# A change to a kernel

A Trainium2 kernel in Tile for eight cores. Each change is traced through the code before it is run; then its result is given, and at the end why.

## The inputs

From the reference program:

~~~python
D_MODEL = 1024
BATCH = 1
SEQ = 512
DEPTH = 2
GRID_W = 64
CTX_LEN = 256
HEAD_DIM = 64
N_HEADS_A = 8
N_KV_A = 2
N_HEADS_B = 8
N_HEADS_C = 8
N_KV_C = 2
MIX_WIDTH = HEAD_DIM * (N_HEADS_A + N_HEADS_B + N_HEADS_C)
Q_BLOCK = 128
NB_ROWS = 8
NB_COLS = 16
WINDOW = 128
ROPE_THETA = 10000.0
EPS = 1e-6
IN_SIZES = (
    N_HEADS_A * HEAD_DIM, N_KV_A * HEAD_DIM, N_KV_A * HEAD_DIM,
    N_HEADS_B * HEAD_DIM, N_HEADS_B * HEAD_DIM, N_HEADS_B * HEAD_DIM,
    N_HEADS_C * HEAD_DIM, N_KV_C * HEAD_DIM, N_KV_C * HEAD_DIM,
    MIX_WIDTH,
)
IN_WIDTH = sum(IN_SIZES)
kernel_name = "hybrid_parallel_groups_flow_backbone"
_drawn_inputs = setup_float32
def setup_float32(seed: int = 0) -> dict:
    key = jax.random.key(0)
    ks = jax.random.split(key, 14)
    f32 = jnp.float32
    n_rel = (2 * NB_ROWS - 1, 2 * NB_COLS - 1)
    return {
        "x": jax.random.normal(ks[0], (BATCH, SEQ, D_MODEL), f32),
        "c": jax.random.normal(ks[1], (BATCH, D_MODEL), f32),
        "ctx": jax.random.normal(ks[2], (BATCH, CTX_LEN, D_MODEL), f32),
        "c_ctx": jax.random.normal(ks[3], (D_MODEL,), f32),
        "norm_w": 1.0 + 0.05 * jax.random.normal(ks[4], (DEPTH, D_MODEL), f32),
        "ada_w": jax.random.normal(ks[5], (DEPTH, D_MODEL, 3 * D_MODEL), f32) * D_MODEL ** -0.5,
        "ada_b": 0.02 * jax.random.normal(ks[6], (DEPTH, 3 * D_MODEL), f32),
        "w_in": jax.random.normal(ks[7], (DEPTH, D_MODEL, IN_WIDTH), f32) * D_MODEL ** -0.5,
        "w_out": jax.random.normal(ks[8], (DEPTH, MIX_WIDTH, D_MODEL), f32) * MIX_WIDTH ** -0.5,
        "q_norm_a": 1.0 + 0.05 * jax.random.normal(ks[9], (DEPTH, HEAD_DIM), f32),
        "k_norm_a": 1.0 + 0.05 * jax.random.normal(ks[10], (DEPTH, HEAD_DIM), f32),
        "rpb_b": 0.1 * jax.random.normal(ks[11], (DEPTH, N_HEADS_B) + n_rel, f32),
        "sink_c": 0.5 * jax.random.normal(ks[12], (DEPTH, N_HEADS_C), f32),
        "final_norm_w": 1.0 + 0.05 * jax.random.normal(ks[13], (D_MODEL,), f32),
    }
def setup_float32(seed=0):
    import zlib
    import numpy as np
    out = dict(_drawn_inputs(seed))
    spreads = {}
    factors = {'norm_w': 2.723,
     'ada_b': 2.702,
     'q_norm_a': 8.0,
     'k_norm_a': 8.0,
     'rpb_b': 8.0,
     'sink_c': 64.0}
    for name, (base, spread) in spreads.items():
        noise = np.random.default_rng([zlib.crc32(name.encode()), seed]).standard_normal(out[name].shape)
        drawn = base * np.exp(spread * noise) if base else spread * noise
        out[name] = __import__('jax').numpy.asarray(drawn.astype(out[name].dtype))
    for name, factor in factors.items():
        out[name] = (out[name] * factor).astype(out[name].dtype)
    return out
def setup_inputs():
    return {k: jnp.asarray(v).astype(jnp.bfloat16) for k, v in setup_float32(0).items()}
~~~

## The kernel

This version passes the check below. Parts that the changes do not touch are left out, as marked.

~~~python
import numpy as np
from concourse import mybir
import concourse.bass as bass
A = mybir.AluOpType
F = mybir.ActivationFunctionType
X = mybir.AxisListType.X
bf = mybir.dt.bfloat16
f16 = mybir.dt.float16
f32 = mybir.dt.float32
CORES = ("core_a", "core_b", "hbm")
G8 = [list(range(8))]
NEG = -1.0e30
# ... lines 13 to 21 left out
def _consts():
# ... lines 23 to 39 left out
    S = np.concatenate([-sin, sin], 1).reshape(4, 128, 64).transpose(1, 0, 2)
# ... lines 41 to 59 left out
class Plan:
    LAT = 200.0
    SAME = {"PE": 0.0, "DVE": 130.0, "ACT": 190.0, "POOL": 100.0, "X": 0.0}
# ... lines 63 to 65 left out
    def add(self, eng, dur, fn, r=(), w=(), at=0.0, fill=False):
        if fill:
            self.fills[len(self.tasks)] = dur if eng == "ANY" else {eng: dur}
            dur = 0.0
        self.tasks.append((eng, float(dur), fn, tuple(r), tuple(w), float(at)))
    def run(self):
# ... lines 72 to 74 left out
        for i, (eng, dur, fn, r, w, at) in enumerate(self.tasks):
            for k in r:
                deps[i] |= set(wr.get(k, ())[-1:])
                rd.setdefault(k, []).append(i)
            for k in w:
                deps[i] |= set(wr.get(k, ())[-1:]) | set(rd.get(k, ()))
                wr.setdefault(k, []).append(i)
# ... lines 82 to 84 left out
        for i in range(n):
            for d in deps[i]:
                succ[d].append(i)
# ... lines 88 to 95 left out
        for i, t in enumerate(self.tasks):
            for k in t[3] + t[4]:
                b = _buf(k)
                if b is not None:
                    bufs[i].add(b)
                    users.setdefault(b, []).append(i)
# ... lines 102 to 119 left out
        while left:
            best, seen = None, []
            for i in left:
# ... lines 123 to 129 left out
                seen.append((st, i))
# ... lines 131 to 144 left out
            for b in bufs[i]:
                if b not in alloc:
                    alloc.add(b)
                    order.setdefault(b.tag, []).append(b)
        used = {}
        for i in sorted(self.fills):
            best = None
            for eng, dur in self.fills[i].items():
                need = dur + 100.0 if eng == "POOL" else 0.55 * dur
# ... lines 154 to 164 left out
        for i in sorted(range(n), key=lambda i: (start[i], i)):
            if self.tasks[i][0] == "ANY":
# ... lines 167 to 170 left out
def kernel(tc, ins, outs):
# ... lines 172 to 175 left out
    d_cs = nc.inline_tensor(cs_np.astype(mybir.dt.np(f16)), name="c_cs")
    d_own = nc.inline_tensor(own_np, name="c_own")
    pools = []
    def pool(**kw):
        p = tc.sbuf_pool(**kw)
        pools.append(p)
# ... lines 182 to 190 left out
    V, S, P, T, D = nc.vector, nc.scalar, nc.gpsimd, nc.tensor, nc.sync
    def after(inst, dep):
        tc.add_manual_dep(inst.ins, dep.ins.name, mybir.DependencyInfo(mybir.DependencyClass.Sync, mybir.DependencyReason.DATA), reason="order")
# ... lines 194 to 196 left out
    S.dma_start(out=cc2[:, 0, :], in_=ins["c"][0].rearrange("(p c) -> p c", p=128))
    D.dma_start(out=cc2[:, 1, :], in_=ins["c_ctx"][:].rearrange("(p c) -> p c", p=128))
    xl = cst.tile([96, 1024], bf, name="xl", tag="xl")
    D.dma_start(out=xl[0:64, :], in_=ins["x"][0])
    D.dma_start(out=xl[64:96, :], in_=ins["ctx"][0])
    idb = cst.tile([128, 128], bf, name="idb")
    ada = [cst.tile([128, 8, 384], bf, name="ada0", tag="ada")]
    D.dma_start(out=ada[0][:], in_=ins["ada_w"][0].rearrange("(p c) n -> p c n", p=128))
    S.dma_start(out=idb[:], in_=d_eye[:])
    S.activation(dum[:, 0:1], dum[:, 1:2], F.Tanh)
    nb = cst.tile([28, 128], bf, name="nb")
    D.dma_start(out=nb[0:16, :], in_=ins["norm_w"][:, :].rearrange("l (c p) -> (l c) p", p=128))
    D.dma_start(out=nb[16:22, :], in_=ins["ada_b"][:, :].rearrange("l (j p) -> (l j) p", p=128))
    wqk = cst.tile([128, 2, 2, 64], bf, name="wqk")
    for i, k in enumerate(("q_norm_a", "k_norm_a")):
        P.dma_start(out=wqk[:, :, i, :], in_=ins[k][:, :].rearrange("(o l) d -> o l d", o=1).broadcast_to([128, 2, 64]))
# ... lines 213 to 215 left out
    pid = D.partition_id()
    W = [cst.tile([128, 8, 1024], bf, name=f"W{l}", tag=f"w{l}") for l in range(2)]
    def load_w(l, part):
        src = ins["w_in"][l].rearrange("(c p) n -> p c n", p=128)
        r64 = pid * 64
        offs = [r64 + o for o in (0, 2304, 768, 1280, 1792, 3072, 4096, 3584)]
        return [D.dma_start(out=W[l][:, :, 64 * i:64 * i + 64], in_=src[:, :, bass.ds(offs[i], 64)]) for i in part]
    def load_kv(l):
        src = ins["w_in"][l].rearrange("(c p) n -> p c n", p=128)
        return [D.dma_start(out=W[l][:, :, 512 + 256 * i:768 + 256 * i], in_=src[:, :, o:o + 256]) for i, o in enumerate((512, 2816))]
    TK = cst.tile([96, 2, 2, 64], f32, name="TK")
    load_kv(0)
    for l in range(2):
        D.dma_start(out=stg[0:1, l, 48:513], in_=ins["rpb_b"][l, 0].rearrange("(o d) j -> o (d j)", o=1))
# ... lines 230 to 233 left out
    snk = cst.tile([128, 2], bf, name="snk")
    def loads_after_mod(dep):
        ds = [D.dma_start(out=TK[:, :, 1, :], in_=d_own[bass.ds(pid * 96, 96), :].rearrange("t (q d) -> t q d", q=2))]
        ds += load_w(0, range(4))
        ds.append(D.dma_start(out=d_stg[:, :].rearrange("(o l) j -> o l j", o=1), in_=stg[:]))
        for d in ds:
            after(d, dep)
    def loads_after_hx(dep):
        ds = [D.dma_start(out=cs[:].rearrange("p a b c -> p (a b c)"), in_=d_cs[:])]
# ... lines 243 to 255 stand in the diff
    BT = [cst.tile([128, 14, 64], bf, name=f"BT{l}") for l in range(2)]
    def load_bias(l):
        ds = []
        if l == 1:
            HB.append([cst.tile([128, 14, 64], bf, name=f"HB{l}{q}", tag=("hb1" if q else f"hb0{l}")) for q in range(2)])
        for q in range(2):
            for h in range(2):
                d0 = (1 - h) if q == 0 else h
                v = d_stg[l]
                src = bass.AP(v.tensor, v.offset + 31 * d0, [(1, 64), (31, 14), (1, 64)])
                ds.append(D.dma_start(out=HB[l][q][64 * h:64 * h + 64, :, :], in_=src))
        return ds
    def mask_q(l):
        P.tensor_tensor(HB[l][0][:], HB[l][0][:], mq.unsqueeze(1).broadcast_to([128, 14, 64]), A.add)
# ... lines 270 to 278 stand in the diff
    P.memset(onesb[:], 1.0)
    epsc = cst.tile([128, 1], f32, name="epsc")
    P.memset(epsc[:], 1e-6)
# ... lines 282 to 287 stand in the diff
    idh = cst.tile([128, 128], f16, name="idh")
    nbT = cst.tile([128, 22], f32, name="nbT")
    modall = [cst.tile([128, 8, 3, 2], f32, name=f"modall{l}") for l in range(2)]
    sx = [cst.tile([128, 8, 2], f32, name=f"sx{l}") for l in range(2)]
    def mod_mm(l, pm):
        for j in range(3):
            for c in range(8):
                T.matmul(pm[:, 4 * j:4 * j + 4], lhsT=ada[l][:, c, 128 * j:128 * j + 128], rhs=ch[:, c, :], start=(c == 0), stop=(c == 7))
    def mod_sum(l, pm, m1, m2):
        pmv = pm[:, 0:12].rearrange("p (j e v) -> p j e v", j=3, e=2)
        V.tensor_tensor(m1[:], pmv[:, :, 0, :], nbT[:, 16 + 3 * l:19 + 3 * l].unsqueeze(2).broadcast_to([128, 3, 2]), A.add)
        return V.tensor_tensor(m2[:], pmv[:, :, 1, :], m1[:], A.add)
    def mod_scale(l):
        ma = modall[l][:].rearrange("p r j v -> p (r j) v")
        return V.scalar_tensor_tensor(sx[l][:], ma[:, 8:16, :], 1.0, nbT[:, 8 * l:8 * l + 8].unsqueeze(2).broadcast_to([128, 8, 2]), A.add, A.mult)
    CW = cst.tile([128, 4, 2, 64], f32, name="CW")
    SW = cst.tile([128, 4, 2, 64], f32, name="SW")
    wq32 = cst.tile([128, 2, 2, 64], f32, name="wq32")
    def rope_a(l, E, part):
        if part == 0:
            E.tensor_tensor(CW[:, :, 0, :], cs[:, 0], wq32[:, l, 0, :].unsqueeze(1).broadcast_to([128, 4, 64]), A.mult)
        if part == 1:
            for a, b in ((0, 32), (32, 0)):
                E.tensor_tensor(SW[:, :, 0, a:a + 32], cs[:, 1, :, a:a + 32], wq32[:, l, 0, b:b + 32].unsqueeze(1).broadcast_to([128, 4, 32]), A.mult)
        if part == 2:
            E.tensor_copy(CW[:, :, 1, :], cs[:, 0])
            E.tensor_copy(SW[:, :, 1, :], cs[:, 1])
    def rope_k(l, E):
        E.tensor_tensor(TK[:, 0, 0, :], TK[:, 0, 1, :], wq32[0:96, l, 1, :], A.mult)
        for a, b in ((0, 32), (32, 0)):
            E.tensor_tensor(TK[:, 1, 0, a:a + 32], TK[:, 1, 1, a:a + 32], wq32[0:96, l, 1, b:b + 32], A.mult)
# ... lines 319 to 325 left out
    sd = cst.tile([128, 96], f32, name="sd")
# ... lines 327 to 333 left out
    RX = cst.tile([128, 2, 8, 64], f16, name="RX", tag="stg")
# ... lines 335 to 346 left out
    def bc(ap, shape):
        return ap.broadcast_to(shape)
# ... lines 349 to 353 left out
    def h4(hf):
        return slice(4 * hf, 4 * hf + 4)
    def table(add, func, r, w):
        add("ACT", 1400, lambda: S.activation(dum[:, 0:1], dum[:, 1:2], func), r, w)
    def inv_rms(add, v, r):
        sl = (xx, cx)[v]
        n = sl.stop - sl.start
        pr = psum("one")
        def mm():
            for c in range(8):
                T.matmul(pr()[:, 0:n], lhsT=onesb[:], rhs=sqt[:, c, sl], start=(c == 0), stop=(c == 7))
        add("PE", 300, mm, r, [pr, ("pr", v)])
        add("ACT", 145 + 0.83 * n, lambda: S.activation(sd[:, sl], pr()[:, 0:n], F.Sqrt, bias=epsc[:]), [pr, "sqrt"], [("sd", v)])
        add("DVE", 65 + 6.3 * n, lambda: V.reciprocal(rsb[:, sl], sd[:, sl]), [("sd", v)], [("rs", v)])
    def warm(add, n, r, tag="pp"):
        pw = psum(tag)
        def mm():
            for _ in range(n):
                T.matmul(pw()[:], lhsT=onesb[:], rhs=onesb[:].unsqueeze(1).broadcast_to([128, 4, 128]), start=True, stop=True)
        add("PE", 265 * n, mm, r, [pw])
    def start_plan(cc):
        pl = Plan()
        add = pl.add
# ... lines 377 to 379 left out
        for k, t in (("cc2", 2300), ("idb", 3400), ("ada", 6450), ("nb", 6600), ("xl", 3900), ("wqk", 6600), ("cs", 0)):
            add("X", 0, None, [], [k], at=t)
        add("ACT", 110, lambda: S.activation(sg[:], cc2[:], F.Tanh, scale=0.5), ["cc2"], ["sg"])
        table(add, F.Sqrt, ["sg"], ["sqrt"])
        add("DVE", 85, lambda: V.scalar_tensor_tensor(cf[:], sg[:], 1.0, cc2[:], A.add, A.mult), ["sg", "cc2"], ["cf"])
        add("DVE", 77, lambda: V.tensor_scalar(cf2[:], cf[:], 0.5, 0.0, A.mult, A.add), ["cf"], ["cf2"])
        add("DVE", 77, lambda: V.tensor_copy(ch[:, :, 0:2].rearrange("p c v -> p v c"), cf2[:]), ["cf2"], ["ch0"])
        add("DVE", 85, lambda: V.tensor_tensor(ch[:, :, 2:4].rearrange("p c v -> p v c"), cf2[:], ch[:, :, 0:2].rearrange("p c v -> p v c"), A.subtract), ["ch0"], ["ch"])
        pt = psum("one", bf, [128, 1024])
        add("PE", 20, lambda: T.transpose(pt()[:, 0:22], nb[0:22, :], idb[0:22, 0:22]), ["nb", "idb"], [pt])
        add("DVE", 88, lambda: V.tensor_copy(nbT[:], pt()[:, 0:22]), [pt], ["nbT"])
        pm = psum("one")
        m1, m2 = wrk.tile([128, 3, 2], f32, name="m1", bufs=1), cst.tile([128, 3, 2], f32, name="m2_0")
        add("PE", 620, lambda: mod_mm(0, pm()), ["ada", "ch"], [pm])
        add("DVE", 280, lambda: loads_after_mod(mod_sum(0, pm(), m1, m2)), [pm, "nbT"], ["m2"])
        def send_mod():
            cc.remote_dma_broadcast_einops(modall[0][:], m2[:], remote_sem=cc.sems[0], repeat="R p j v -> S p R j v")
            cc.wait_inc(cc.sems[0], 16, acquire=[modall[0][:]])
        add("POOL", 60, send_mod, ["m2"], ["tm"])
# ... lines 399 to 401 left out
        for hf in range(2):
            def tr(hf=hf):
                for c in range(4):
                    T.transpose(px[hf]()[:, c, :], xl[:, 512 * hf + 128 * c:512 * hf + 128 * c + 128], idb[0:96, 0:96])
            add("PE", 330, tr, ["xl", "idb"], [px[hf]])
            add("ACT", 412, lambda hf=hf: S.activation(sqt[:, h4(hf), :], px[hf]()[:], F.Square, scale=1.0 / 32), [px[hf]], [("sq", hf)])
            add("DVE", 465, lambda hf=hf: V.tensor_copy(XT[:, h4(hf), :], px[hf]()[:]), [px[hf]], [("X", hf), (px[hf], "e")])
        for v in (1, 0):
            inv_rms(add, v, [("sq", 0), ("sq", 1)])
        ma = modall[0][:].rearrange("p r j v -> p (r j) v")
        tmp = sbuf("scr", 3, [128, 8, 96], f32)
        tmp2 = sbuf("scr", 3, [128, 8, 96], f32)
        xs = [("X", 0), ("X", 1)]
        add("DVE", 332, lambda: V.tensor_tensor(tmp()[:, :, cx], XT[:, :, cx], bc(rsb[:, cx].unsqueeze(1), [128, 8, 32]), A.mult), xs + [("rs", 1)], [(tmp, 1)])
        add("DVE", 602, lambda: V.tensor_tensor(tmp()[:, :, xx], XT[:, :, xx], bc(rsb[:, xx].unsqueeze(1), [128, 8, 64]), A.mult), xs + [("rs", 0)], [(tmp, 0)])
        add("DVE", 332, lambda: V.tensor_tensor(tmp2()[:, :, cx], tmp()[:, :, cx], bc(sx[0][:, :, 1:2], [128, 8, 32]), A.mult), [(tmp, 1), "sx"], [(tmp2, 1)])
        add("DVE", 335, lambda: V.tensor_tensor(hTc[:], tmp2()[:, :, cx], bc(ma[:, 0:8, 1:2], [128, 8, 32]), A.add), [(tmp2, 1)], ["hTc"])
        for c in range(8):
            if c < 4:
                add("ACT", 333, lambda c=c: S.activation(hTx[:, c, :], tmp()[:, c, xx], F.Identity, bias=ma[:, c, 0:1], scale=sx[0][:, c, 0:1]), [(tmp, 0), "sx"], [("hTx", c)])
            else:
                add("DVE", 223, lambda c=c: V.tensor_scalar(hTx[:, c, :], tmp()[:, c, xx], sx[0][:, c, 0:1], ma[:, c, 0:1], A.mult, A.add), [(tmp, 0), "sx"], [("hTx", c)])
        def send(i, dst, src):
            cc.remote_dma_broadcast_einops(dst[:], src[:], remote_sem=cc.sems[i], repeat="R p c t -> S p c R t")
            cc.wait_inc(cc.sems[i], 16, acquire=[dst[:]])
        hx = [("hTx", c) for c in range(8)]
        add("POOL", 60, lambda: send(1, HC, hTc), ["hTc"], ["HC"])
# ... lines 429 to 435 stand in the diff
        add("X", 0, None, [], ["tk"], at=10200)
        add("DVE", 260, lambda: rope_k(0, V), ["wq32", "tk"], ["TK"])
        add("DVE", 110, lambda: V.tensor_copy(idh[:], idb[:]), ["idb"] + hx, ["idh"])
        warm(add, 2, [px[1]], "s")
        warm(add, 1, [("pr", 0)], "s")
        warm(add, 9, [("pr", 0), pm], "s")
        return pl
    blk = {}
    def open_block(bufs, sems):
        blk["cm"] = tc.collective(replica_groups=G8, shared_outs=bufs, sems=sems)
# ... lines 446 to 452 stand in the diff
        w = 96 if full else 64
        hc, hx, vgw, late = (3900, 7500, 10800, 15500) if full else (700, 4400, 0, 0)
        qk, sbs = {}, {}
        def project(t, p, a, n, cb=None):
            first = None
            for c in range(8):
                m = T.matmul(p()[:, 0:n], lhsT=ht(t, c), rhs=W[l][:, c, a:a + n], start=(c == 0), stop=(c == 7))
# ... lines 460 to 462 left out
        def kv_own():
# ... lines 464 to 467 left out
            def part(k):
                return pk()[0:96, :].rearrange("p (s k g d) -> p s k g d", s=2, k=2, g=2)[:, :, k]
            scr = sbuf("scr", 3, [96, 3, 2, 2, 64], f32)
            def sbk():
                return scr()[:, 0]
            def m1():
                return scr()[:, 1]
            def m2():
                return scr()[:, 2]
            sq = sbuf("sqk", 1, [96, 2, 64], f32)
            ss = sbuf("ssk", 1, [96, 2], f32)
            rs = sbuf("rsk", 1, [96, 2], f32)
            kst = sbuf("kst", 1, [96, 2, 2, 64], f16)
            vst = sbuf("vst", 1, [96, 2, 2, 64], f16)
            add("PE", 2200, mm, [], [pk])
            add("ACT", 264, lambda: S.copy(sbk(), part(0)), [pk], [(scr, "b"), (pk, "e")])
            add("ACT", 200, lambda: S.activation(sq()[:], sbk()[:, 0], F.Square, scale=0.125), [(scr, "b")], [sq])
# ... lines 485 to 499 stand in the diff
                pt = psum("s", f16, [128, 2, 96])
                def tr(st=st, pt=pt):
                    for g in range(2):
                        T.transpose(pt()[:, g, :], st()[:, g].rearrange("p s d -> p (s d)"), idh[0:96, 0:96])
                def out(g, k, pt, E):
                    E(SKV[:, 4 * g:4 * g + 4, k, :], bc(pt()[:, g, :].unsqueeze(1), [128, 4, 96]))
                add("PE", 150, tr, keys, [pt])
                add("ACT", 371, lambda k=k, pt=pt: out(0, k, pt, S.copy), [pt], [("SKV", k, 0), (pt, "e")])
                add("DVE", 470, lambda k=k, pt=pt: out(1, k, pt, V.tensor_copy), [pt], [("SKV", k, 1), (pt, "e")])
            def send():
                cc = blk["cc"]
                for i, (dst, sl) in enumerate(((RX, xx), (RC, cx))):
                    cc.remote_dma_broadcast_einops(dst[:], SKV[:, :, :, sl], remote_sem=cc.sems[4 - l + i], rearrange="R p S k t -> S p k R t")
                for i, dst in enumerate((RX, RC)):
                    cc.wait_inc(cc.sems[4 - l + i], 16, acquire=[dst[:]])
            add("POOL", 60, send, [("SKV", k, g) for k in range(2) for g in range(2)], ["TKV"])
# ... lines 516 to 522 stand in the diff
                for t in range(6):
                    i = RX[:, 1, 2 * t:2 * t + 2, :] if t < 4 else RC[:, 1, 4 * t - 16:4 * t - 12, :]
                    T.transpose(pt2()[:, t, :], i.rearrange("p r t -> p (r t)"), idh[:])
            def vac(E, t):
                E(V1[l][:, t, 0:2, 0:64], pt2()[:, t, :].rearrange("p t (h d) -> p t h d", h=2))
            add("PE", 420, tr2, ["RKV"], [pt2])
            add("DVE", 470, lambda: vac(V.tensor_copy, slice(0, 3)), [pt2], [("VAC", 0), (pt2, "e")])
# ... lines 530 to 545 left out
        def qk_post(j):
            t0 = 2 * j
            q, sb = qk[j], sbs[j]
            sq = sbuf("sq", 1, [128, 2, 64], f32)
            ss = sbuf("ssa", 3, [128, 2], f32)
            rs = sbuf("rsa", 3, [128, 2], f32)
            m1 = sbuf("rm1", 2, [128, 2, 2, 64], f32)
            both = [(sb, 0), (sb, 1)]
            add("ACT", 200, lambda: S.activation(sq()[:], sb()[:, :, 0, :], F.Square, scale=0.125), both, [sq])
            def red():
                V.tensor_reduce(ss()[:], sq()[:], axis=X, op=A.add)
                V.tensor_scalar(ss()[:], ss()[:], 1e-6, 0.0, A.add, A.add)
            add("DVE", 400, red, [sq], [ss])
            add("POOL", 664, lambda: P.tensor_tensor(rs()[:], ss()[:], mhalf[:, 0:2], A.pow), [ss], [rs])
            if t0 < 4:
                m2 = sbuf("rm2", 2, [128, 2, 2, 64], f32)
                def swap():
                    for a, b in ((0, 32), (32, 0)):
                        P.tensor_tensor(m2()[:].rearrange("p t h d -> p (t h) d")[:, :, a:a + 32],
                                        sb()[:].rearrange("p t h d -> p (t h) d")[:, :, b:b + 32],
                                        SW[:, t0:t0 + 2].rearrange("p t h d -> p (t h) d")[:, :, a:a + 32], A.mult)
                add("POOL", 830, swap, both + ["SW"], [m2])
                add("DVE", 335, lambda: V.tensor_tensor(m1()[:], sb()[:], CW[:, t0:t0 + 2], A.mult), both + ["CW"], [m1])
                add("DVE", 202, lambda: V.tensor_tensor(m1()[:, :, 0, :], m1()[:, :, 0, :], m2()[:, :, 0, :], A.add), [m2], [m1])
                add("POOL", 420, lambda: P.tensor_tensor(q()[:, :, 1, :], m1()[:, :, 1, :], m2()[:, :, 1, :], A.add), [m1, m2], [(q, "C", 0), (q, "C", 1)])
            else:
                add("POOL", 410, lambda: P.tensor_tensor(m1()[:, :, 0, :], sb()[:, :, 0, :], bc(wq32[:, l, 0, :].unsqueeze(1), [128, 2, 64]), A.mult), both, [m1])
            add("DVE", 202, lambda: V.tensor_tensor(q()[:, :, 0, :], m1()[:, :, 0, :], bc(rs()[:].unsqueeze(2), [128, 2, 64]), A.mult), [m1, rs], [(q, "A")])
        def qk_tr(j, nq, b):
# ... lines 575 to 584 left out
            if nq == 1:
                add("ACT", 264, lambda: S.copy(KT[0:64, 2, tk], ptq()[0:64, :]), [ptq], [("KT", 2, j)])
                return
            h = 2 if b else 0
            add("DVE", 198, lambda: V.tensor_scalar(QT[0:64, h, tk], ptq()[0:64, :], 0.125, 0.0, A.mult, A.add), [ptq], [("QT", h, j), (ptq, "e")])
            if b:
                add("ACT", 264, lambda: S.copy(KT[0:64, 2, tk], ptq()[64:128, :]), [ptq], [("KT", 2, j), (ptq, "e")])
            else:
                add("ACT", 264, lambda: S.activation(QT[0:64, 1, tk], ptq()[64:128, :], F.Copy, scale=0.125), [ptq], [("QT", 1, j), (ptq, "e")])
        def v_post(t, p, a):
            add("ACT", 104, lambda: S.copy(V1[l][:, t, 2, 0:64], p()[:, a:a + 64]), [p], [("V", t)])
        def vg(t):
# ... lines 597 to 603 stand in the diff
            return [("QT", h, 0), ("QT", h, 1)]
        def all_k(h):
            return [("KT", h, 0), ("KT", h, 1)]
        def s_ctx(h, t):
            s = psum("s", f32, [128, 2, 256])
            def mm():
                for i in range(2):
                    T.matmul(s()[:, i, :], lhsT=QT[:, h, 128 * (t + i):128 * (t + i) + 128], rhs=KT[:, h, 512:768], start=True, stop=True)
            add("PE", 240, mm, [("QR", h), ("QT", h, t // 2), ("KT", h, 2)], [s])
            add("DVE", 598, lambda: V.tensor_reduce(mc[l][h][:, t:t + 2], s()[:], axis=X, op=A.max, negate=True), [s], [("mc", h, t)])
        def s_pass(h, t):
# ... lines 615 to 617 left out
            def mm():
                q = QT[:, h, 128 * t:128 * t + 128]
                T.matmul(s()[:, 0:n], lhsT=q, rhs=KT[:, h, 128 * lo:128 * hi], start=True, stop=(h == 0))
# ... lines 621 to 628 left out
            add("PE", (240, 260, 460)[h], mm, [("QR", h), ("QT", h, t // 2)] + all_k(h) + (["biasq"] if h == 2 else []), [s])
            add("DVE", 65 + 1.04 * n, lambda: V.tensor_reduce(mt[l][h][:, t:t + 1], s()[:, 0:n], axis=X, op=A.max, negate=True), [s], [("mt", h, t)])
        def rows(h, t0, n, key):
            pr = psum("one")
            def mm():
                for i in range(n):
                    T.matmul(pr()[0:65, 128 * i:128 * i + 128], lhsT=Mz[h][:, t0 + i, :], rhs=idh[:], start=True, stop=True)
            add("PE", 60 * n, mm, [("Mz", h, t0)], [pr])
            add("ACT", 51 + 107 * n, lambda: S.copy(QT[64:65, h, 128 * t0:128 * (t0 + n)], pr()[64:65, 0:128 * n]), [pr], [key])
        def s_end(h):
            r = [("mt", h, t) for t in range(4)] + [("mc", h, 0), ("mc", h, 2)]
            if h == 1:
                add("DVE", 130, lambda: V.scalar_tensor_tensor(Mz[1][:, 0:4, 64], mt[l][1][:, 0:4], nsnk[:, l:l + 1], mc[l][1][:], A.min, A.min), r + ["snk"], [("Mz", h, 0)])
            else:
                add("DVE", 130, lambda: V.tensor_tensor(Mz[h][:, 0:4, 64], mt[l][h][:, 0:4], mc[l][h][:], A.min), r, [("Mz", h, 0)])
            rows(h, 0, 4, ("QR", h))
        def st_pass(h, k, PT):
# ... lines 646 to 649 left out
            def mm():
                T.matmul(s()[:, 0:n], lhsT=KT[:, h, 128 * k:128 * k + 128], rhs=QT[:, h, 128 * lo:128 * hi], start=True, stop=not masked)
# ... lines 652 to 659 left out
            add("PE", 460 if h == 2 and k < 4 else 250, mm, [("QR", h), ("KT", h, k // 2)] + all_q(h) + (["biast"] if h == 2 else []), [s])
            add("ACT", 51 + 0.83 * n, lambda: S.activation(PT()[:, k, 128 * lo:128 * hi], s()[:, 0:n], F.Exp), [s], [(PT, k)])
# ... lines 662 to 664 left out
        def normalise(h, y):
            rec = sbuf("rec", 3, [128, 2, 3], f32)
            yg = sbuf("yg", 2, [128, 2, 3, 64], f32)
            if h == 1:
                es = sbuf("es", 2, [128, 2, 3], f32)
                es1.append(es)
                dn = sbuf("dn", 2, [128, 2, 3], f32)
                add("ACT", 190, lambda: S.activation(es()[:, :, 0:2], Mz[1][:, 0:4, 64].rearrange("p (a b) -> p a b", a=2), F.Exp, bias=sinkf[:, l:l + 1]), [("Mz", 1, 0), "snk"], [(es, 0)])
                if full:
                    add("ACT", 190, lambda: S.activation(es()[:, :, 2], Mz[1][:, 4:6, 64], F.Exp, bias=sinkf[:, l:l + 1]), [("Mz", 1, 4), "snk"], [(es, 1)])
                add("DVE", 75, lambda: V.scalar_tensor_tensor(dn()[:, :, 0:nb], es()[:, :, 0:nb], 2.0, y()[:, :, :, 64], A.mult, A.add), [y, (es, 0), (es, 1)], [dn])
                add("DVE", 100, lambda: V.reciprocal(rec()[:, :, 0:nb], dn()[:, :, 0:nb]), [dn], [rec])
            else:
                add("DVE", 100, lambda: V.reciprocal(rec()[:, :, 0:nb], y()[:, :, :, 64]), [y], [rec])
            add("DVE", 65 + 67 * nt, lambda: V.tensor_tensor(yg()[:, :, 0:nb, :], y()[:, :, :, 0:64], gt[:, :, 0:nb, 64 * h:64 * h + 64], A.mult), [y] + [("gt", t) for t in range(nt)], [yg])
            for a in range(2):
                add("DVE", 65 + 67 * nb, lambda a=a: V.tensor_tensor(U16[:, a, 0:nb, h, :], yg()[:, a, 0:nb, :], bc(rec()[:, a, 0:nb].unsqueeze(2), [128, nb, 64]), A.mult), [yg, rec], [("U", h, a)])
# ... lines 682 to 688 left out
        def ctx_scores(h, PC):
            s = psum("s", f32, [128, 2, 256])
            def mm1():
                for t in range(2):
                    T.matmul(s()[:, t, :], lhsT=QT[:, h, 512 + 128 * t:640 + 128 * t], rhs=KT[:, h, 512:768], start=True, stop=True)
# ... lines 694 to 699 left out
            add("PE", 240, mm1, [("QRc", h), ("QT", h, 2), ("KT", h, 2)], [s])
            add("DVE", 860 if h == 1 else 598, mx, [s] + (["snk"] if h == 1 else []), [("Mz", h, 4)])
            rows(h, 4, 2, ("QRc", h))
            s2 = psum("st", f32, [128, 2, 256])
            def mm2():
                for i in range(2):
                    T.matmul(s2()[:, i, :], lhsT=KT[:, h, 512 + 128 * i:640 + 128 * i], rhs=QT[:, h, 512:768], start=True, stop=True)
            add("PE", 240, mm2, [("QRc", h), ("QT", h, 2), ("KT", h, 2)], [s2])
            add("ACT", 478, lambda: S.activation(PC()[:], s2()[:], F.Exp), [s2], [PC])
# ... lines 709 to 714 left out
        def send_u(h):
# ... lines 716 to 725 left out
                    add("DVE", 65 + 2.1 * w, lambda pu=pu: V.tensor_copy(SU[h][:, 4:8, 0:w], pu()[:, :, 0:w]), [pu], [("SU", h, 1)])
# ... lines 727 to 730 left out
            add("POOL", 60, send, [("SU", h, 0), ("SU", h, 1)], [("TU", h)])
            add("X", 1300, None, [("TU", h)], [("RU", h)])
        po = [psum("pp", f32, [128, 4, 96] if full else None) for _ in range(2 if full else 1)]
        def out_mm(h, hf, start, stop):
            i = (0, 2, 1)[h]
            def mm():
                if full:
                    for c in range(4):
                        n = 512 * hf + 128 * c
                        for d in range(4):
                            T.matmul(po[hf]()[:, c, :], lhsT=WO[0][:, i, d, n:n + 128], rhs=RU[h][:, d, :], start=(start and c == 0 and d == 0), stop=(stop and c == 3 and d == 3))
                else:
                    for d in range(4):
                        for k in range(2):
                            T.matmul(po[0]()[64 * k:64 * k + 64, :], lhsT=RU[h][:, d, 0:64], rhs=WOg[:, i, d, 512 * k:512 * k + 512], start=False, stop=(stop and d == 3))
            add("PE", 700 if full else 1080, mm, [("RU", h), "wo"] + ([] if full else [("wg", i, k, d) for d in range(4) for k in range(2)]), [po[hf]])
        if not full:
            add("POOL", 1400, lambda: P.memset(QT[64:65, :, 0:512], 0.0), [], [("QR", h) for h in range(3)])
        kv_own()
        if full:
            add("X", 0, None, [], ["cs"], at=7900)
# ... lines 752 to 758 stand in the diff
        for t in (4, 5, 0, 1, 2, 3):
            p = psum("pp")
            nq = 2 if full or t < 4 else 1
            a, n = (0, 256) if nq == 2 else (192, 128)
            add("PE", 4.15 * n, lambda t=t, p=p, a=a, n=n: project(t, p, a, n, on_first if t == 4 else None), [("ht", t)], [p])
            qk_evac(t, p, nq)
# ... lines 765 to 768 left out
        if full:
            add("X", 0, None, [], ["hb0"], at=12600)
            add("X", 0, None, [], ["hb1_"], at=13900)
            add("POOL", 1830, lambda: mask_q(0), ["hb0"], ["biasq"])
            add("POOL", 1830, lambda: mask_t(0), ["hb1_"], ["biast"])
# ... lines 774 to 778 left out
        if full:
            def sinks():
                V.tensor_scalar(nsnk[:], snk[:], -1.0, 0.0, A.mult, A.add)
                V.tensor_copy(sinkf[:], snk[:])
            add("X", 0, None, [], ["snk0"], at=late)
            add("DVE", 130, sinks, ["snk0"], ["snk"])
# ... lines 785 to 803 left out
        if full:
            pm = psum("one")
            m1, m2 = wrk.tile([128, 3, 2], f32, name="m1", bufs=1), cst.tile([128, 3, 2], f32, name="m2_1")
            add("X", 0, None, [], ["ada1"], at=16000)
            add("PE", 750, lambda: mod_mm(1, pm()), ["ada1"], [pm])
            add("DVE", 300, lambda: mod_sum(1, pm(), m1, m2), [pm], ["m2"])
            def send_mod():
                cc = blk["cc"]
                cc.remote_dma_broadcast_einops(modall[1][:], m2[:], remote_sem=cc.sems[3], repeat="R p j v -> S p R j v")
                cc.wait_inc(cc.sems[3], 16, acquire=[modall[1][:]])
            add("POOL", 60, send_mod, ["m2"], ["tm"])
            add("X", 1700, None, ["tm"], ["modall1"])
            add("DVE", 85, lambda: mod_scale(1), ["modall1"], ["sx1"])
            add("X", 0, None, [], ["hb1"], at=28000)
            add("POOL", 1650, lambda: mask_q(1), ["hb1"], ["biasq1"], fill=True)
            add("POOL", 1650, lambda: mask_t(1), ["hb1"], ["biast1"], fill=True)
            add("POOL", 2100, lambda: [rope_a(1, P, e) for e in range(2)] + [rope_k(1, P)], [], ["CW", "SW", "TK"], at=20000)
            def gate_row():
                D.dma_start(out=d_gate[:].rearrange("(c p) -> p c", p=128), in_=modall[1][:].rearrange("p r j v -> p (r j) v")[:, 16:24, 0])
                D.dma_start(out=gbc[:], in_=d_gate[:].rearrange("(o n) -> o n", o=1).broadcast_to([128, 1024]))
            add("X", 5000, gate_row, ["modall1"], ["gbc"])
            gb = sbuf("scr", 3, [128, 8, 96], f32)
            def gate_cols():
                ma = modall[0][:].rearrange("p r j v -> p (r j) v")
                P.tensor_copy(gb()[:, :, xx], bc(ma[:, 16:24, 0:1], [128, 8, 64]))
                P.tensor_copy(gb()[:, :, cx], bc(ma[:, 16:24, 1:2], [128, 8, 32]))
            add("POOL", 890, gate_cols, [], [gb], at=16000)
        else:
            res = [cst.tile([128, 8, 64], bf, name=f"res{i}") for i in range(2)]
            add("POOL", 520, lambda: P.tensor_copy(res[0][:], XT[:, :, xx]), [], ["r0"], at=17000)
            add("POOL", 1000, lambda: P.tensor_tensor(res[1][:], XT[:, :, xx], res[0][:], A.subtract), ["r0"], ["r1"])
            for j, i in enumerate((1, 0, 2)):
# ... lines 836 to 842 stand in the diff
                        for hf in range(2):
                            T.matmul(po[0]()[64 * hf:64 * hf + 64, 128 * c:128 * c + 128], lhsT=res[k][:, 4 * hf + c, :], rhs=idb[:], start=(c == 0 and k == 0), stop=False)
            add("PE", 550, residual, ["r0", "r1"] + [("V", t) for t in range(4)] + [("gt", t) for t in range(4)], [po[0]])
        add("X", 0, None, [], ["wo"], at=20000 if full else 16000)
        for h in heads:
            for hf in range(2 if full else 1):
                out_mm(h, hf, h == heads[0], h == heads[2])
        if full:
            table(add, F.Sqrt, last + [("SU", 1, 0)], ["sqrt"])
            ma = modall[1][:].rearrange("p r j v -> p (r j) v")
            tmp = sbuf("scr", 3, [128, 8, 96], f32)
            tmp2 = sbuf("scr", 3, [128, 8, 96], f32)
            for v, sl in ((1, cx), (0, xx)):
                wd = sl.stop - sl.start
                for hf in range(2):
                    add("DVE", 65 + 4.2 * wd, lambda hf=hf, sl=sl: V.tensor_tensor(tmp2()[:, h4(hf), sl], po[hf]()[:, :, sl], gb()[:, h4(hf), sl], A.mult), [po[hf], gb], [(tmp2, v, hf)])
                parts = [slice(0, 8)] if v else [h4(0), h4(1)]
                for k, c in enumerate(parts):
                    n = c.stop - c.start
                    src = [(tmp2, v, 0), (tmp2, v, 1)] if v else [(tmp2, v, k)]
                    add("DVE", 65 + 1.04 * n * wd, lambda c=c, sl=sl: V.tensor_tensor(XT[:, c, sl], tmp2()[:, c, sl], XT[:, c, sl], A.add), src, [("X", v, k)])
                    add("ACT", 95 + 0.83 * n * wd, lambda c=c, sl=sl: S.activation(sqt[:, c, sl], XT[:, c, sl], F.Square, scale=1.0 / 32), [("X", v, k)], [("sq", v, k)])
                inv_rms(add, v, [("sq", v, k) for k in range(len(parts))])
            add("DVE", 332, lambda: V.tensor_tensor(tmp()[:, :, cx], XT[:, :, cx], bc(sx[1][:, :, 1:2], [128, 8, 32]), A.mult), [("X", 1, 0), "sx1"], [(tmp, 1)])
            add("DVE", 332, lambda: V.tensor_tensor(tmp()[:, :, cx], tmp()[:, :, cx], bc(rsb[:, cx].unsqueeze(1), [128, 8, 32]), A.mult), [("rs", 1)], [(tmp, 1)])
            add("DVE", 335, lambda: V.tensor_tensor(hTc[:], tmp()[:, :, cx], bc(ma[:, 0:8, 1:2], [128, 8, 32]), A.add), [(tmp, 1)], ["hTc"])
# ... lines 869 to 875 left out
            add("POOL", 100, switch, ["tm"] + [("TU", h) for h in range(3)], ["hblk"])
            add("POOL", 60, lambda: send_hx(0, HC, hTc), ["hTc", "hblk"], ["HC"])
            add("X", 6500, None, ["HC"], ["end"])
            for hf in range(2):
                add("DVE", 331, lambda hf=hf: V.tensor_tensor(tmp()[:, h4(hf), xx], XT[:, h4(hf), xx], bc(rsb[:, xx].unsqueeze(1), [128, 4, 64]), A.mult), [("rs", 0), ("X", 0, hf)], [(tmp, 0, hf)])
            for c in (0, 4, 3, 7, 1, 5, 2, 6):
                r = [(tmp, 0, c // 4), "sx1"]
                if c in (3, 7):
                    add("POOL", 300, lambda c=c: P.tensor_scalar(hTx[:, c, :], tmp()[:, c, xx], sx[1][:, c, 0:1], ma[:, c, 0:1], A.mult, A.add), r, [("hTx", c)])
                elif c < 4:
                    add("ACT", 333, lambda c=c: S.activation(hTx[:, c, :], tmp()[:, c, xx], F.Identity, bias=ma[:, c, 0:1], scale=sx[1][:, c, 0:1]), r, [("hTx", c)])
                else:
                    add("DVE", 223, lambda c=c: V.tensor_scalar(hTx[:, c, :], tmp()[:, c, xx], sx[1][:, c, 0:1], ma[:, c, 0:1], A.mult, A.add), r, [("hTx", c)])
            hx_ = [("hTx", c) for c in range(8)]
            warm(add, 4, [po[1]], "st")
            warm(add, 3, [("pr", 1)], "st")
# ... lines 892 to 898 stand in the diff
            add("POOL", 120, lambda: P.tensor_copy(fold[:, 64:128], fold[:, 0:64]), ["fold0"], ["fold"])
            fz = sbuf("scr", 3, [128, 512], f32)
            pt = psum("one")
            add("ACT", 615, lambda: S.activation(sqt[:].rearrange("p c t -> p (c t)")[:, 0:512], po[0]()[:], F.Square, scale=1.0 / 32, accum_out=ssx[:, 0:1]), [po[0]], ["ss", (po[0], "s")])
            add("DVE", 602, lambda: V.tensor_tensor(fz()[:], po[0]()[:], fw[:], A.mult), [po[0], (po[0], "s")], [fz])
            add("PE", 100, lambda: T.matmul(pt()[:, 0:1], lhsT=fold[:], rhs=ssx[:, 0:1], start=True, stop=True), ["ss", "fold"], [pt])
            add("ACT", 150, lambda: S.activation(ssx[:, 1:2], pt()[:, 0:1], F.Sqrt, bias=epsc[:]), [pt, "sqrt"], ["sd"])
            add("DVE", 75, lambda: V.reciprocal(ssx[:, 2:3], ssx[:, 1:2]), ["sd"], ["rs"])
            add("ACT", 350, lambda: S.activation(fin[:, 0:256], fz()[:, 0:256], F.Copy, scale=ssx[:, 2:3]), [fz, "rs"], ["f0"])
            add("DVE", 230, lambda: V.tensor_scalar(fin[:, 256:512], fz()[:, 256:512], ssx[:, 2:3], 0.0, A.mult, A.add), [fz, "rs"], ["f1"])
        return pl
    P.memset(KT[64:65, :, :], 1.0)
    for l in range(2):
        P.memset(V1[l][:, :, :, 64:65], 2.0)
    d_gate = nc.dram_tensor("d_gate", [1024], f32)
    gbc = cst.tile([128, 1024], f32, name="gbc")
    WOg = WO[1][:].bitcast(f16)
# ... lines 916 to 922 stand in the diff
    E = mybir.EngineType
    with tc.manual_schedule(engines={E.PE, E.Activation, E.DVE, E.Pool}):
        with tc.collective(replica_groups=G8, shared_outs=[modall[0][:], HC[:], HX[:]], sems=3) as cc:
# ... lines 926 to 932 stand in the diff
        for q in range(2):
            cc.remote_dma_broadcast_einops(allf[q][:], fin[:, 256 * q:256 * q + 256], remote_sem=cc.sems[q], repeat="R p f -> S p R f")
        for q in range(2):
            cc.wait_inc(cc.sems[q], 16, acquire=[allf[q][:]])
    for q in range(2):
        for hf in range(2):
            n = slice(512 * hf + 256 * q, 512 * hf + 256 * q + 256)
            (D, S)[hf].dma_start(out=outs[0][0].rearrange("(r t) n -> t r n", r=8)[:, :, n], in_=allf[q][64 * hf:64 * hf + 64])
# ... lines 941 to 943 left out
~~~

## The check

Each version is built for the chip and then run in the instruction-level simulator with its race detector on. The run must end, and the outputs must be finite and agree with the reference within bounds. A version can fail by a data race, a semaphore race, a deadlock, NaN or inf, wrong values, a read of memory that it has not written, or a refusal by the build. The simulator fills memory that was never written with NaN and refuses most reads of bytes that still belong to an earlier tile. Tile gives a tile its slot at its first write; tiles of one tag take their slots in the order in which the code first writes them, while other ready work may be reordered; a deadlock over slots is found when the kernel is built.

## Change 1, to the kernel above

~~~diff
--- before.py
+++ after.py
@@ -243,13 +243,17 @@
         ds += load_w(0, range(4, 8))
         ds.append(D.dma_start(out=smallc[:], in_=d_small[:]))
         ds += load_bias(0)
-        ds.append(D.dma_start(out=snk[:], in_=ins["sink_c"][:, :].rearrange("l o -> o l").broadcast_to([128, 2])))
+        for d in ds:
+            after(d, dep)
+    def loads_after_kv(dep):
+        ds = [D.dma_start(out=snk[:], in_=ins["sink_c"][:, :].rearrange("l o -> o l").broadcast_to([128, 2]))]
         ada.append(cst.tile([128, 8, 384], bf, name="ada1", tag="ada"))
         ds.append(D.dma_start(out=ada[1][:], in_=ins["ada_w"][1].rearrange("(p c) n -> p c n", p=128)))
         ds += load_wo(0)
         ds += load_bias(1)
         ds += load_kv(1)
         ds += load_w(1, range(8))
+        ds += load_wo(1, (1,))
         for d in ds:
             after(d, dep)
     HB = [[cst.tile([128, 14, 64], bf, name=f"HB{l}{q}", tag=("hb1" if q else f"hb0{l}")) for q in range(2)] for l in range(1)]
@@ -270,9 +274,9 @@
     def mask_t(l):
         P.tensor_tensor(BT[l][:], HB[l][1][:, ::-1, ::-1], mtr.unsqueeze(1).broadcast_to([128, 14, 64]), A.add)
     WO = [cst.tile([128, 3, 4, 1024], bf, name=f"WO{l}", tag=f"wo{l}") for l in range(2)]
-    def load_wo(l):
+    def load_wo(l, part=(1, 0, 2)):
         w = ins["w_out"][l]
-        return [D.dma_start(out=WO[l][:, i], in_=w[512 * i:512 * i + 512, :].rearrange("(p d) n -> p d n", p=128)) for i in (1, 0, 2)]
+        return [D.dma_start(out=WO[l][:, i], in_=w[512 * i:512 * i + 512, :].rearrange("(p d) n -> p d n", p=128)) for i in part]
     mhalf = cst.tile([128, 4], f32, name="mhalf")
     P.memset(mhalf[:], -0.5)
     onesb = cst.tile([128, 128], bf, name="onesb")
@@ -282,6 +286,7 @@
     KT = cst.tile([128, 3, 768], f16, name="KT")
     QT = cst.tile([128, 3, 768], f16, name="QT")
     V.memset(KT[64:128], 0.0)
+    V.memset(QT[64:128], 0.0)
     Mz = [cst.tile([128, 6, 65], f16, name=f"Mz{h}") for h in range(3)]
     V1 = [cst.tile([128, 6, 3, 65], f16, name=f"V1{l}") for l in range(2)]
     ch = cst.tile([128, 8, 4], f16, name="ch")
@@ -429,7 +434,6 @@
         add("POOL", 60, lambda: send(2, HX, hTx), hx + ["HC"], ["HX"])
         add("X", 4500, None, ["HC"], ["end"])
         add("X", 1500, None, ["HX"], ["end2"])
-        table(add, F.Exp, [("sd", 0), ("sd", 1)] + hx[0:4], ["exp"])
         g = hx + ["wqk"]
         add("POOL", 1060, lambda: [P.memset(m[:], 0.0) for m in Mz], [], ["Mz"])
         add("DVE", 202, lambda: V.tensor_copy(wq32[:], wqk[:]), ["wqk"] + hx, ["wq32"])
@@ -446,7 +450,7 @@
         blk["cc"] = blk["cm"].__enter__()
     def close_block():
         blk.pop("cm").__exit__(None, None, None)
-    def layer_plan(l, on_first):
+    def layer_plan(l, on_first, on_kv):
         pl = Plan()
         add = pl.add
         full = l == 0
@@ -485,15 +489,16 @@
             add("DVE", 335, lambda: V.tensor_copy(vst()[:].rearrange("p g s d -> p s g d"), part(1)), [pk], [vst, (pk, "e")])
             def red():
                 V.tensor_reduce(ss()[:], sq()[:], axis=X, op=A.add)
-                V.tensor_scalar(ss()[:], ss()[:], 1e-6, 0.0, A.add, A.add)
-            add("DVE", 400, red, [sq], [ss])
-            add("POOL", 664, lambda: P.tensor_tensor(rs()[:], ss()[:], mhalf[0:96, 0:2], A.pow), [ss], [rs])
+            add("DVE", 202, red, [sq], [ss])
+            add("ACT", 150, lambda: S.activation(rs()[:], ss()[:], F.Sqrt, bias=epsc[0:96]), [ss], [(rs, 0)])
+            table(add, F.Exp, [(rs, 0)], ["exp"])
+            add("DVE", 75, lambda: V.reciprocal(rs()[:], rs()[:]), [(rs, 0)], [rs])
             def swap():
                 for a, b in ((0, 32), (32, 0)):
                     V.tensor_tensor(m2()[:, :, :, a:a + 32], sbk()[:, :, :, b:b + 32], bc(TK[:, 1, :, a:a + 32].unsqueeze(2), [96, 2, 2, 32]), A.mult)
             add("DVE", 335, lambda: V.tensor_tensor(m1(), sbk(), bc(TK[:, 0].unsqueeze(2), [96, 2, 2, 64]), A.mult), [(scr, "b"), "TK"], [(scr, "m1")])
             add("DVE", 404, swap, [(scr, "b"), "TK"], [(scr, "m2")])
-            add("POOL", 420, lambda: P.tensor_tensor(kst()[:, :, 1, :], m1()[:, 1], m2()[:, 1], A.add), [(scr, "m1"), (scr, "m2")], [(kst, 1)])
+            add("DVE", 202, lambda: V.tensor_tensor(kst()[:, :, 1, :], m1()[:, 1], m2()[:, 1], A.add), [(scr, "m1"), (scr, "m2")], [(kst, 1)])
             add("DVE", 202, lambda: V.tensor_tensor(m1()[:, 0], m1()[:, 0], m2()[:, 0], A.add), [(scr, "m1"), (scr, "m2")], [(scr, "a")])
             add("DVE", 202, lambda: V.tensor_tensor(kst()[:, :, 0, :], m1()[:, 0], bc(rs()[:].unsqueeze(2), [96, 2, 64]), A.mult), [(scr, "a"), rs], [(kst, 0)])
             for k, (st, keys) in enumerate(((kst, [(kst, 0), (kst, 1)]), (vst, [vst]))):
@@ -516,7 +521,11 @@
             add("X", 2000, None, ["TKV"], ["RKV"])
             for h in range(2):
                 pr = slice(64 * h, 64 * h + 64)
-                add("DVE", 330, lambda h=h, pr=pr: V.tensor_copy(KT[0:64, h, 0:512], RX[pr, 0].rearrange("p r t -> p (r t)")), ["RKV"], [("KT", h, 0), ("KT", h, 1)])
+                def kc(h=h, pr=pr):
+                    i = V.tensor_copy(KT[0:64, h, 0:512], RX[pr, 0].rearrange("p r t -> p (r t)"))
+                    if h == 0:
+                        on_kv(i)
+                add("DVE", 330, kc, ["RKV"], [("KT", h, 0), ("KT", h, 1)])
                 add("ACT", 264, lambda h=h, pr=pr: S.copy(KT[0:64, h, 512:768], RC[pr, 0].rearrange("p r t -> p (r t)")), ["RKV"], [("KT", h, 2)])
             pt2 = psum("st", f16, [128, 6, 128])
             def tr2():
@@ -597,7 +606,7 @@
             p = psum("pp")
             th = sbuf("th", 2, [128, 192], f32)
             add("PE", 1060, lambda: project(t, p, 256, 256), [("ht", t), "wvg"], [p])
-            add("ACT", 211, lambda: S.activation(th()[:], p()[:, 64:256], F.Tanh, scale=0.5), [p], [th, (p, "e")])
+            add("ACT", 211, lambda: S.activation(th()[:], p()[:, 64:256], F.Tanh, scale=0.5), [p, "exp"], [th, (p, "e")])
             v_post(t, p, 0)
             add("DVE", 270, lambda: V.scalar_tensor_tensor(gt[:, pos(t)[0], pos(t)[1], :], th()[:], 1.0, p()[:, 64:256], A.add, A.mult), [p, th], [("gt", t), (p, "e")])
         def all_q(h):
@@ -752,7 +761,6 @@
             for e in range(3):
                 add("DVE", (335, 404, 404)[e], lambda e=e: rope_a(0, V, e), ["cs"], [("CW", e)])
             add("X", 0, None, [("CW", e) for e in range(3)], ["CW", "SW"])
-            add("DVE", 1207, lambda: V.memset(QT[64:128], 0.0), ["CW"], [("QR", h) for h in range(3)])
         add("X", 0, None, [], [("ht", 4), ("ht", 5)], at=hc)
         add("X", 0, None, [], [("ht", t) for t in range(4)], at=hx)
         add("X", 0, None, [], ["wvg"], at=vgw)
@@ -836,7 +844,7 @@
                 for hf in range(2):
                     for d in range(4):
                         n = slice(512 * hf, 512 * hf + 512)
-                        add("ANY", {"POOL": 1150.0, "DVE": 600.0}, lambda e, i=i, d=d, n=n: (P if e == "POOL" else V).tensor_tensor(WOg[:, i, d, n], WO[1][:, i, d, n], gbc[:, n], A.mult), [], [("wg", i, hf, d)], at=9000 + 4000 * j, fill=True)
+                        add("ANY", {"POOL": 1150.0, "DVE": 600.0}, lambda e, i=i, d=d, n=n: (P if e == "POOL" else V).tensor_tensor(WOg[:, i, d, n], WO[1][:, i, d, n], gbc[:, n], A.mult), [("KT", 0, 0)] if j else [], [("wg", i, hf, d)], at=(6500, 14000, 17500)[j], fill=True)
             def residual():
                 for c in range(4):
                     for k in range(2):
@@ -892,7 +900,6 @@
             warm(add, 7, [("pr", 0)])
             add("POOL", 60, lambda: send_hx(1, HX, hTx), hx_ + ["HC"], ["HX"])
             add("X", 3000, None, ["HX"], ["end2"])
-            table(add, F.Exp, [("sd", 0), ("sd", 1)] + hx_, ["exp"])
         else:
             table(add, F.Sqrt, [(PT, k) for k in range(6)] + [("SU", 1, 0), (es1[0], 0)], ["sqrt"])
             add("POOL", 150, lambda: P.tensor_tensor(fold[:, 0:64], idb[:, 0:64], idb[:, 64:128], A.add), [], ["fold0"], at=18000)
@@ -916,7 +923,7 @@
     fin = cst.tile([128, 512], bf, name="fin")
     fw = cst.tile([128, 512], bf, name="fw")
     def loads_layer1(first):
-        for d in load_wo(1):
+        for d in load_wo(1, (0, 2)):
             after(d, first)
         for hf in range(2):
             after(D.dma_start(out=fw[64 * hf:64 * hf + 64, :], in_=ins["final_norm_w"][512 * hf:512 * hf + 512].rearrange("(o n) -> o n", o=1).broadcast_to([64, 512])), first)
@@ -926,7 +933,7 @@
             start_plan(cc).run()
         for l in range(2):
             open_block([RU[h][:] for h in range(3)] + [RX[:], RC[:]] + ([modall[1][:]] if l == 0 else []), 6 - l)
-            layer_plan(l, loads_layer1 if l else loads_after_hx).run()
+            layer_plan(l, None if l else loads_after_hx, loads_layer1 if l else loads_after_kv).run()
             close_block()
     allf = [cst.tile([128, 8, 256], bf, name=f"allf{q}", tag=("wo0", "w0")[q]) for q in range(2)]
     with tc.collective(replica_groups=G8, shared_outs=[a[:] for a in allf], sems=2) as cc:
~~~

### Trace

1. The diff, hunk by hunk.
 - Loads: `snk`, `ada[1]` (tag "ada"), `load_wo(0)`, `load_bias(1)` (tags "hb01", "hb1"), `load_kv(1)` and `load_w(1, ...)` move to `loads_after_kv`, which adds `load_wo(1, (1,))` (tag "wo1", index 1).
 - `load_wo` takes `part`.
 - `V.memset(QT[64:128], 0.0)` moves to setup, out of the layer 0 plan.
 - The `F.Exp` table task leaves the start plan.
 - `layer_plan` takes `on_kv`.
 - `kv_own`: `rs` comes from ACT Sqrt plus DVE reciprocal, an Exp table task follows, and one add moves from POOL to DVE.
 - `kc` calls `on_kv` at the first K copy.
 - The Tanh in `vg` reads "exp".
 - The gate products get a dependency on ("KT", 0, 0) for j > 0, and new times.
 - The `F.Exp` table task at the end of layer 0 goes.
 - `loads_layer1` loads parts 0 and 2; the run call passes the new callbacks.

2. Callback plumbing. Layer 0 gets `on_first=loads_after_hx`, `on_kv=loads_after_kv`; layer 1 gets `None` and `loads_layer1`. With l = 1, `project(t, p, a, n, on_first if t == 4 else None)` passes None for all six t. In the passing code five of six calls already passed None, and the parameter defaults to None, so the value is handled. `kc` binds h and pr by default arguments and runs once with h = 0. Its `i` is the result of `V.tensor_copy`. `after` needs `dep.ins`, and `loads_after_mod(mod_sum(...))` already takes a DVE result in that role.

3. Is `snk` loaded before `sinks` reads it, in trace order? Tasks are emitted by `sorted(range(n), key=lambda i: (start[i], i))`, so `kc` of layer 0 must start before `sinks`, which starts no earlier than `late` = 15500.
 - Estimate along the chain: PE 0 to 2200, copy to about 2660, square to about 3050, reduction to about 3460, Sqrt to about 3810.
 - Reciprocal ends about 4080, the kst product about 4480, transposes about 4830, SKV copies about 5500.
 - The send starts about 5700, RKV comes 2000 plus latencies later, and `kc` starts near 8000.
 - The three rope tasks at 7900 add 335 + 404 + 404 on DVE, and the early evacuations some more. That is near 9000 to 10000, over 5000 below the limit.
 - The exact queueing sits in left-out lines of `run`, but the margin is wide.
 The other moved names are read later still: `ada[1]` at 16000, "wo" at 20000, "hb1" at 28000. `ada[1]` and `HB[1]` are indexed inside lambdas, after the appends.

4. Can the queue order of D close a cycle? The new loads wait for `kc`, which waits for RX from all cores. RX needs `kv_own`, which uses W[0] columns from `load_kv(0)`, TK from `loads_after_mod`, and `idh`. All are issued independently of `kc`. Within `loads_after_kv`, `ada[1]` needs ada0 free, and its last reader is `mod_mm(0)` in the start plan. The second bias tile needs `HB[0][1]` released by `mask_t(0)` on POOL near 13900, which needs `load_bias(0)` and `smallc`; both remain in `loads_after_hx`. Nothing ahead of `mask_t(0)` needs W[1] or WO[1]. `sinks` and `mod_mm(1)` wait for DMAs ahead of the bias loads. The chain ends without returning to `kc`.

5. Slot order. "ada" goes ada0 then ada1. "hb1" goes HB[0][1], written in `loads_after_hx`, then HB[1][1] in `loads_after_kv`. `allf[0]` takes "wo0" only after layer 1. `WO[1]` is first written earlier than before; among the printed tiles none other carries "wo1". The declarations in lines 319 to 346 are left out in part, so another user of that tag cannot be excluded from the text, but no printed line points to one.

6. WO[1] is now loaded in two portions. Part 1 is traced in layer 0 and parts 0 and 2 at `kc` of layer 1. The products use `enumerate((1, 0, 2))`: j = 0 reads index 1, j = 1 reads 0, j = 2 reads 2.
 - j = 0 has no dependency and starts from 6500. Its source was traced in the previous plan, as was `gbc` through `gate_row`, so both writes precede the read.
 - j = 1 and j = 2 could precede their loads if placed before `kc`. They read ("KT", 0, 0), which `kc` writes, and `kv_own()` runs earlier in the code, so `deps[i] |= set(wr.get(k, ())[-1:])` includes `kc`. Their times 14000 and 17500 also lie well past it.
 The gap search is partly left out; fills with read keys exist already ("hb1" for `mask_q(1)`).
 Does a later DMA overwrite an in-place product of j = 0? `load_wo(1, (0, 2))` writes `WO[l][:, i]` with i = 0 and 2, each 8 KiB per partition, disjoint from index 1. `WOg` is the same bytes as f16, the same width, so indices match.

7. QT. The setup memset covers partitions 64 to 127, all three heads, 768 columns. Before `rows` writes row 64, `s_ctx` and `s_pass` read it as 0, the first-pass value. The key ("QR", h) then has no writer for those readers in layer 0; `rows` still takes them through `rd.get(k)`, and `st_pass` takes `rows` as writer. Rows 65 to 127 are zero for every use. KT has 1.0 in row 64 and 0 below, unchanged. Layer 1 keeps its POOL memset of row 64 for columns 0 to 511; `ctx_scores` belongs to columns 512 to 767. A partition start of 64 with 64 partitions matches the KT memset beside it. No read precedes the memset.

8. Normalisation. `sq` is (0.125x)², so the sum over 64 is the mean. Before: (mean + 1e-6)^-0.5. Now: Sqrt(mean + `epsc`) with `epsc` = 1e-6, then `V.reciprocal` in place. The bias `epsc[0:96]` is [96, 1] on the 96 partitions of `ss`, written by a setup memset. The Trainium skill advises this pair in place of the Rsqrt function. The measured Sqrt error of tens of ULP is small against bf16 inputs. The product reads key `rs`, written by the reciprocal, not (rs, 0), so it cannot take the unreciprocated value.

9. The moved add, `kst()[:, :, 1, :]`, has fp32 SBUF inputs in one tile starting at partition 0 and f16 output in SBUF. That is legal on DVE, with both inputs in one quadrant. It reads m1[:, 1], while the next add alters m1[:, 0]; the slices are disjoint.

10. Tables. The removed tasks only activate `dum`. "exp" has a writer in `kv_own` before any `vg` reads it, so no wait is orphaned. The skill says a load is placed by the compiler before every activation that needs one, and Tanh shares the Exp set; a different order costs time. Semaphores, including `cc.sems[4 - l + i]` and the counts 6 - l, are unaltered.

11. Weighing. No fault follows from the printed lines. The riskiest access is the layer 1 read of WO[1] index 0 or 2, which without the key could be traced before its load if placed before `kc`; `[("KT", 0, 0)] if j else []` closes it. Next is `snk` against `sinks`, closed by about 9000 against 15500. The remainder is the unseen gap placement and tags. The forecast is a pass.

Verdict before the run: it passes the check (chance of passing: 83 in 100).

### Result

The version passed the check.

## Why change 1 passed

A near version read memory that it had not written, or went out of bounds:

~~~text
concourse.bass_interp.WorkerFailure: Worker process crashed during simulation: 1 (exit code 1), 2 (exit code 1), 3 (exit code 1), 4 (exit code 1), 5 (exit code 1), 6 (exit code 1), 8 (exit code 1)
Worker 1 raised RuntimeError: Attempt to read data for sbuf tensor WO1_141 (id: 25) accessed memory that's uninitialized
(The other workers' errors are in this exception's `raised`, and on stderr.)
~~~

From that version to this one:

~~~diff
--- before.py
+++ after.py
@@ -254,4 +254,5 @@
         ds += load_kv(1)
         ds += load_w(1, range(8))
+        ds += load_wo(1, (1,))
         for d in ds:
             after(d, dep)
@@ -274,7 +275,7 @@
         P.tensor_tensor(BT[l][:], HB[l][1][:, ::-1, ::-1], mtr.unsqueeze(1).broadcast_to([128, 14, 64]), A.add)
     WO = [cst.tile([128, 3, 4, 1024], bf, name=f"WO{l}", tag=f"wo{l}") for l in range(2)]
-    def load_wo(l):
+    def load_wo(l, part=(1, 0, 2)):
         w = ins["w_out"][l]
-        return [D.dma_start(out=WO[l][:, i], in_=w[512 * i:512 * i + 512, :].rearrange("(p d) n -> p d n", p=128)) for i in (1, 0, 2)]
+        return [D.dma_start(out=WO[l][:, i], in_=w[512 * i:512 * i + 512, :].rearrange("(p d) n -> p d n", p=128)) for i in part]
     mhalf = cst.tile([128, 4], f32, name="mhalf")
     P.memset(mhalf[:], -0.5)
@@ -844,5 +845,5 @@
                     for d in range(4):
                         n = slice(512 * hf, 512 * hf + 512)
-                        add("ANY", {"POOL": 1150.0, "DVE": 600.0}, lambda e, i=i, d=d, n=n: (P if e == "POOL" else V).tensor_tensor(WOg[:, i, d, n], WO[1][:, i, d, n], gbc[:, n], A.mult), [], [("wg", i, hf, d)], at=9000 + 4000 * j, fill=True)
+                        add("ANY", {"POOL": 1150.0, "DVE": 600.0}, lambda e, i=i, d=d, n=n: (P if e == "POOL" else V).tensor_tensor(WOg[:, i, d, n], WO[1][:, i, d, n], gbc[:, n], A.mult), [("KT", 0, 0)] if j else [], [("wg", i, hf, d)], at=(6500, 14000, 17500)[j], fill=True)
             def residual():
                 for c in range(4):
@@ -923,5 +924,5 @@
     fw = cst.tile([128, 512], bf, name="fw")
     def loads_layer1(first):
-        for d in load_wo(1):
+        for d in load_wo(1, (0, 2)):
             after(d, first)
         for hf in range(2):
~~~

The place most easily broken is the first read of `WO[1]`. The gate products of layer 1 are fills, so each lands wherever its times and dependencies let it. In layer 1 the loads are traced only when `kc` runs `on_kv(i)`, which is `loads_layer1`. A product emitted before that reads a tile that no instruction has yet written.

Two lines keep it right. `ds += load_wo(1, (1,))` in `loads_after_kv` traces index 1 during layer 0, so the j = 0 products always come after it. `[("KT", 0, 0)] if j else []` makes the products of indices 0 and 2 follow `kc`, whose body traces `load_wo(1, (0, 2))`.

The near version has neither. All of `load_wo(1)` comes from `kc`, and the products carry `[]` with `at=9000 + 4000 * j`. Its message, "WO1_141 ... accessed memory that's uninitialized", names that tile. The message names no instruction, but among the printed lines only a gate product can be the first reader, because `out_mm` of layer 1 waits for the `("wg", ...)` keys that the products write. `load_wo(1)` covers the whole tile, so a product found unwritten bytes only by being emitted ahead of `kc`. Which j it was is not shown; j = 0, placed from 9000 on, is the earliest. The rule comes from the code and the message: within one plan a fill is ordered only by its `at` time and its keys, and a load traced inside another task's callback in the same plan is certain to precede the fill, whatever the times, only if the fill's keys make it depend on that task.

On a chip. No chip run of this version is shown, and a pass in the simulator leaves that open.

The trace in hindsight. The forecast was right. Step 6 decided it: it put the j = 0 source in the previous plan and closed j = 1 and 2 by the key. The near run shows the fault that these two close, though not that j = 1 or 2 would have met it. No conclusion of a step is false, but two details are loose. Step 3's chain leaves out the 1400 of the Exp table task, which is queued on ACT after the Sqrt and can hold up an SKV copy, so "SKV copies about 5500" is probably a few hundred too low; the margin covers it. Step 8 credits the Trainium skill with the pair of instructions, but the skill names the reciprocal first and Sqrt second, the reverse of the code's order; in exact arithmetic the two agree. Step 3's times, "near 9000 to 10000" for layer 0's `kc`, are an estimate, as queueing lines are left out; the pass settles that `snk` is written before `sinks`. Step 5 left other users of "wo1" open; the pass settles this for the simulator. Step 2 took `None` for `on_first` as handled, though the lines of `project` that use `cb` are left out; the pass supports it. Step 6 also leaned on the partly unseen gap search.

To carry over. When loads move into a callback traced by another task, check that every time-placed reader of their tile has a key written by that task, a source traced in an earlier plan, or a time well past that task, as `sinks` has for `snk`.
